# MoE expert loop: token gather split around the activation transposes, with one uniform loop over all experts and one extra gather per round

A Trainium2 kernel in raw Bass, reviewed for correctness before it was run.

## The reference

~~~python
import jax, jax.numpy as jnp
from jax import lax
import numpy as np
D_MODEL = 1024
BATCH = 1
SEQ = 128
DEPTH = 1
DEC_BATCH = 1
DEC_SEQ = 256
PAST_LEN = 128
GRID_W = 64
N_MIXERS = 2
N_SSM_LAYERS = (DEPTH + N_MIXERS - 1) // N_MIXERS
N_FNET_LAYERS = DEPTH // N_MIXERS
SSM_WIDTH = D_MODEL
SSM_GROUP = 16
SSM_GROUPS = SSM_WIDTH // SSM_GROUP
STATE_DIM = 64
FNET_GROUPS = 8
FNET_GROUP = D_MODEL // FNET_GROUPS
N_EXPERTS = 16
N_EXPERT_GROUPS = 4
EXPERTS_PER_GROUP = N_EXPERTS // N_EXPERT_GROUPS
TOP_K = 2
D_EXPERT = 1024
N_MOD = 6
EPS = 1e-6
DT_MIN = 1e-3
DT_MAX = 1e-1
kernel_name = "hybrid_s5_fnet_moe_diffusion_step"
def rms_norm(x, g):
    xf = x.astype(jnp.float32)
    y = xf * lax.rsqrt(jnp.mean(xf * xf, axis=-1, keepdims=True) + EPS)
    return (y * g.astype(jnp.float32)).astype(x.dtype)
def _linrec_combine(left, right):
    a1r, a1i, b1r, b1i = left
    a2r, a2i, b2r, b2i = right
    return (a2r * a1r - a2i * a1i,
            a2r * a1i + a2i * a1r,
            a2r * b1r - a2i * b1i + b2r,
            a2r * b1i + a2i * b1r + b2i)
def zoh_discretize(lam_re, lam_im, log_dt, b_re, b_im):
    f32 = jnp.float32
    lr = lam_re.astype(f32)
    li = lam_im.astype(f32)
    dt = jnp.exp(log_dt.astype(f32))[:, None]
    mag = jnp.exp(lr * dt)
    a_re = mag * jnp.cos(li * dt)
    a_im = mag * jnp.sin(li * dt)
    den = lr * lr + li * li
    nr = a_re - 1.0
    f_re = ((nr * lr + a_im * li) / den)[..., None]
    f_im = ((a_im * lr - nr * li) / den)[..., None]
    br = b_re.astype(f32)
    bi = b_im.astype(f32)
    return a_re, a_im, f_re * br - f_im * bi, f_re * bi + f_im * br
def ssm_scan(u_g, a_re, a_im, bb_re, bb_im, c_re, c_im, h0_re, h0_im, reverse):
    f32 = jnp.float32
    seq = u_g.shape[1]
    x_re = jnp.einsum("blgh,gph->blgp", u_g, bb_re)
    x_im = jnp.einsum("blgh,gph->blgp", u_g, bb_im)
    first, last = (-1, 0) if reverse else (0, -1)
    h0r = h0_re.astype(f32)
    h0i = h0_im.astype(f32)
    x_re = x_re.at[:, first].add(a_re * h0r - a_im * h0i)
    x_im = x_im.at[:, first].add(a_re * h0i + a_im * h0r)
    shape = (1, seq) + a_re.shape
    _, _, h_re, h_im = lax.associative_scan(
        _linrec_combine,
        (jnp.broadcast_to(a_re, shape), jnp.broadcast_to(a_im, shape), x_re, x_im),
        reverse=reverse, axis=1)
    y = (jnp.einsum("blgp,ghp->blgh", h_re, c_re.astype(f32))
         - jnp.einsum("blgp,ghp->blgh", h_im, c_im.astype(f32)))
    return y, h_re[:, last], h_im[:, last]
def ssm_mixer(h, w_in, lam_re, lam_im, log_dt, b_re, b_im, c_re, c_im, d_skip, w_glu,
              h0_re, h0_im):
    bsz, seq, _ = h.shape
    u = (h @ w_in).astype(jnp.float32)
    u_g = u.reshape(bsz, seq, SSM_GROUPS, SSM_GROUP)
    y = u * d_skip.astype(jnp.float32)
    fin_re, fin_im = [], []
    for d in range(2):
        a_re, a_im, bb_re, bb_im = zoh_discretize(lam_re[d], lam_im[d], log_dt[d],
                                                  b_re[d], b_im[d])
        y_d, f_re, f_im = ssm_scan(u_g, a_re, a_im, bb_re, bb_im, c_re[d], c_im[d],
                                   h0_re[:, d], h0_im[:, d], reverse=(d == 1))
        y = y + y_d.reshape(bsz, seq, SSM_WIDTH)
        fin_re.append(f_re)
        fin_im.append(f_im)
    val, gate = jnp.split(jax.nn.gelu(y).astype(h.dtype) @ w_glu, 2, axis=-1)
    return val * jax.nn.sigmoid(gate), jnp.stack(fin_re, axis=1), jnp.stack(fin_im, axis=1)
def fourier_mixer(h, w_out):
    bsz, seq, _ = h.shape
    u = h.astype(jnp.float32).reshape(bsz, seq, FNET_GROUPS, FNET_GROUP)
    f = jnp.fft.fft2(u, axes=(1, 3), norm="ortho")
    y = jnp.real(f).reshape(bsz, seq, D_MODEL).astype(h.dtype)
    return y @ w_out
def moe(h, router_w, router_b, w_gate, w_up, w_down):
    bsz, seq, dm = h.shape
    t = h.reshape(-1, dm)
    scores = jax.nn.sigmoid((t @ router_w).astype(jnp.float32))
    biased = scores + router_b.astype(jnp.float32)
    grp = biased.reshape(-1, N_EXPERT_GROUPS, EXPERTS_PER_GROUP)
    grp_score = lax.top_k(grp, TOP_K)[0].sum(-1)
    best = jnp.argmax(grp_score, axis=-1)
    mask = jnp.repeat(jax.nn.one_hot(best, N_EXPERT_GROUPS, dtype=jnp.bool_),
                      EXPERTS_PER_GROUP, axis=-1)
    _, top_idx = lax.top_k(jnp.where(mask, biased, -jnp.inf), TOP_K)
    top_w = jnp.take_along_axis(scores, top_idx, axis=-1)
    top_w = top_w / jnp.sum(top_w, axis=-1, keepdims=True)
    combine = jnp.einsum("nk,nke->ne", top_w,
                         jax.nn.one_hot(top_idx, N_EXPERTS, dtype=jnp.float32))
    g = jnp.einsum("nd,edf->nef", t, w_gate)
    u = jnp.einsum("nd,edf->nef", t, w_up)
    a = jax.nn.silu(g) * u * combine[:, :, None].astype(t.dtype)
    y = jnp.einsum("nef,efd->nd", a, w_down)
    return y.reshape(bsz, seq, dm)
def run_stream(x, cond, h0_re, h0_im, p):
    fin_re, fin_im = [], []
    for i in range(DEPTH):
        mod = (jax.nn.silu(cond) @ p["w_ada"][i] + p["b_ada"][i])[:, None, :]
        sh1, sc1, g1, sh2, sc2, g2 = jnp.split(mod, N_MOD, axis=-1)
        h = rms_norm(x, p["norm_mix"][i]) * (1 + sc1) + sh1
        j = i // N_MIXERS
        if i % N_MIXERS == 0:
            m, f_re, f_im = ssm_mixer(
                h, p["ssm_w_in"][j], p["ssm_lam_re"][j], p["ssm_lam_im"][j],
                p["ssm_log_dt"][j], p["ssm_b_re"][j], p["ssm_b_im"][j],
                p["ssm_c_re"][j], p["ssm_c_im"][j], p["ssm_d"][j], p["ssm_w_glu"][j],
                h0_re[:, j], h0_im[:, j])
            fin_re.append(f_re)
            fin_im.append(f_im)
        else:
            m = fourier_mixer(h, p["fnet_w_out"][j])
        x = x + g1 * m
        h = rms_norm(x, p["norm_ffn"][i]) * (1 + sc2) + sh2
        x = x + g2 * moe(h, p["router_w"], p["router_b"], p["moe_w_gate"][i],
                         p["moe_w_up"][i], p["moe_w_down"][i])
    return rms_norm(x, p["norm_final"]), jnp.stack(fin_re, axis=1), jnp.stack(fin_im, axis=1)
def setup_inputs(seed: int = 0) -> dict:
    key = jax.random.key(seed)
    ks = iter(jax.random.split(key, 40))
    f32 = jnp.float32
    def nrm(shape, scale):
        return scale * jax.random.normal(next(ks), shape, f32)
    st_shape = (DEC_BATCH, N_SSM_LAYERS, 2, SSM_GROUPS, STATE_DIM)
    n_idx = jnp.arange(STATE_DIM, dtype=f32)
    lam_shape = (N_SSM_LAYERS, 2, SSM_GROUPS, STATE_DIM)
    return {
        "x_prompt": nrm((BATCH, SEQ, D_MODEL), 1.0),
        "x_sample": nrm((DEC_BATCH, DEC_SEQ, D_MODEL), 1.0),
        "c": nrm((DEC_BATCH, D_MODEL), 1.0),
        "state_ssm_re": nrm(st_shape, 0.3),
        "state_ssm_im": nrm(st_shape, 0.3),
        "c_ctx": nrm((D_MODEL,), 1.0),
        "norm_mix": 1.0 + nrm((DEPTH, D_MODEL), 0.02),
        "norm_ffn": 1.0 + nrm((DEPTH, D_MODEL), 0.02),
        "w_ada": nrm((DEPTH, D_MODEL, N_MOD * D_MODEL), 0.5 * D_MODEL ** -0.5),
        "b_ada": nrm((DEPTH, N_MOD * D_MODEL), 0.02),
        "ssm_w_in": nrm((N_SSM_LAYERS, D_MODEL, SSM_WIDTH), D_MODEL ** -0.5),
        "ssm_lam_re": -0.5 + nrm(lam_shape, 0.01),
        "ssm_lam_im": jnp.pi * n_idx + nrm(lam_shape, 0.01),
        "ssm_log_dt": jax.random.uniform(next(ks), (N_SSM_LAYERS, 2, SSM_GROUPS), f32,
                                         np.log(DT_MIN), np.log(DT_MAX)),
        "ssm_b_re": nrm((N_SSM_LAYERS, 2, SSM_GROUPS, STATE_DIM, SSM_GROUP), (2 * SSM_GROUP) ** -0.5),
        "ssm_b_im": nrm((N_SSM_LAYERS, 2, SSM_GROUPS, STATE_DIM, SSM_GROUP), (2 * SSM_GROUP) ** -0.5),
        "ssm_c_re": nrm((N_SSM_LAYERS, 2, SSM_GROUPS, SSM_GROUP, STATE_DIM), STATE_DIM ** -0.5),
        "ssm_c_im": nrm((N_SSM_LAYERS, 2, SSM_GROUPS, SSM_GROUP, STATE_DIM), STATE_DIM ** -0.5),
        "ssm_d": nrm((N_SSM_LAYERS, SSM_WIDTH), 1.0),
        "ssm_w_glu": nrm((N_SSM_LAYERS, SSM_WIDTH, 2 * D_MODEL), SSM_WIDTH ** -0.5),
        "fnet_w_out": nrm((N_FNET_LAYERS, D_MODEL, D_MODEL), D_MODEL ** -0.5),
        "router_w": nrm((D_MODEL, N_EXPERTS), D_MODEL ** -0.5),
        "router_b": nrm((N_EXPERTS,), 0.01),
        "moe_w_gate": nrm((DEPTH, N_EXPERTS, D_MODEL, D_EXPERT), D_MODEL ** -0.5),
        "moe_w_up": nrm((DEPTH, N_EXPERTS, D_MODEL, D_EXPERT), D_MODEL ** -0.5),
        "moe_w_down": nrm((DEPTH, N_EXPERTS, D_EXPERT, D_MODEL), D_EXPERT ** -0.5),
        "norm_final": 1.0 + nrm((D_MODEL,), 0.02),
    }
def reference(x_prompt, x_sample, c, state_ssm_re, state_ssm_im, c_ctx,
              norm_mix, norm_ffn, w_ada, b_ada,
              ssm_w_in, ssm_lam_re, ssm_lam_im, ssm_log_dt, ssm_b_re, ssm_b_im,
              ssm_c_re, ssm_c_im, ssm_d, ssm_w_glu,
              fnet_w_out, router_w, router_b, moe_w_gate, moe_w_up, moe_w_down,
              norm_final):
    p = dict(norm_mix=norm_mix, norm_ffn=norm_ffn, w_ada=w_ada, b_ada=b_ada,
             ssm_w_in=ssm_w_in, ssm_lam_re=ssm_lam_re, ssm_lam_im=ssm_lam_im,
             ssm_log_dt=ssm_log_dt, ssm_b_re=ssm_b_re, ssm_b_im=ssm_b_im,
             ssm_c_re=ssm_c_re, ssm_c_im=ssm_c_im, ssm_d=ssm_d, ssm_w_glu=ssm_w_glu,
             fnet_w_out=fnet_w_out, router_w=router_w, router_b=router_b,
             moe_w_gate=moe_w_gate, moe_w_up=moe_w_up, moe_w_down=moe_w_down,
             norm_final=norm_final)
    zeros = jnp.zeros((x_prompt.shape[0], N_SSM_LAYERS, 2, SSM_GROUPS, STATE_DIM), jnp.float32)
    y_prompt, new_state_re, new_state_im = run_stream(x_prompt, c_ctx[None, :], zeros, zeros, p)
    y_sample, _, _ = run_stream(x_sample, c, state_ssm_re, state_ssm_im, p)
    return (y_prompt, y_sample, new_state_re, new_state_im)
_drawn_inputs = setup_inputs
def setup_inputs(seed=0):
    import zlib
    import numpy as np
    out = dict(_drawn_inputs(seed))
    spreads = {}
    factors = {'norm_mix': 3.237, 'ssm_lam_re': 14.291, 'norm_final': 7.795, 'norm_ffn': 3.336}
    for name, (base, spread) in spreads.items():
        noise = np.random.default_rng([zlib.crc32(name.encode()), seed]).standard_normal(out[name].shape)
        drawn = base * np.exp(spread * noise) if base else spread * noise
        out[name] = __import__('jax').numpy.asarray(drawn.astype(out[name].dtype))
    for name, factor in factors.items():
        out[name] = (out[name] * factor).astype(out[name].dtype)
    return out
~~~

## The kernel before

This version passed the check below.

Parts that the change does not touch are left out, as marked.

~~~python
from contextlib import ExitStack
import math
import concourse.bass as bass
from concourse import mybir
F32 = mybir.dt.float32
I32 = mybir.dt.int32
U32 = mybir.dt.uint32
ALU = mybir.AluOpType
ACT = mybir.ActivationFunctionType
AX = mybir.AxisListType
P = 128
D = 1024
KT = D // P
T_CTX, T_LAT = 128, 256
T = T_CTX + T_LAT
NT = T // P
G, GS, NS = 64, 16, 64
GP = G // 2
DG = 2 * GP
L = 4
CC, CL = T_CTX // L, T_LAT // L
C = CC + CL
CTX0, LAT0 = 1, CC + 3
CX = C + 4
SLOTS = CX
NP_V = L + 1
NE, NGRP, EPG = 16, 4, 4
FE = 1024
CAP = 96
TT = CAP // 32
ROUNDS = T // CAP
EPS = 1e-6
ADA_BANK = (0, 6, 7)
ADA_SLOTS = (0, 1, 2, 3, 8, 9, 10, 11)
OOB = 1 << 20
UNIT = 2048
NU = 12
MAGIC = 12582912.0
# ... lines 39 to 44 left out
PI_SAFE = 3.1415925
GLU_BANK = (2, 4, 0, 6, 2, 4)
PW_R, PW_I, FW_R, FW_I = 16, 20, 24, 28
EXP_C = [1.0 / 5040, 1.0 / 720, 1.0 / 120, 1.0 / 24, 1.0 / 6, 0.5, 1.0]
def build(nc, x_prompt, x_sample, c, state_re, state_im, c_ctx, norm_mix, norm_ffn, w_ada, b_ada,
          w_in, lam_re, lam_im, log_dt, b_re, b_im, c_re, c_im, ssm_d, w_glu, router_w, router_b,
          w_gate, w_up, w_down, norm_final, y_prompt, y_sample, new_re, new_im):
    y2_d = nc.dram_tensor("y2_scratch", [2 * T, D], F32, kind="Internal").ap()
    rows_d = nc.dram_tensor("ada_rows", [2, 2, 4, 512], F32, kind="Internal").ap()
    list_d = nc.dram_tensor("slot_list", [NE * T, 1], I32, kind="Internal").ap()
    ctx = ExitStack()
    with ctx:
        def sb(name, shape, dt=F32):
            return ctx.enter_context(nc.sbuf_tensor(name, shape, dt))
        def sem(name):
            return ctx.enter_context(nc.semaphore(name))
# ... lines 61 to 101 left out
        S = [sreg[:, d * (SLOTS - 2) * DG:d * (SLOTS - 2) * DG + (SLOTS - 2 + 2 * d) * DG].rearrange(
# ... lines 103 to 129 left out
        V = vreg[:, :].rearrange("p (g r k h) -> p g r k h", r=2, k=NP_V, h=GS)
# ... lines 131 to 164 left out
        ps = [ctx.enter_context(nc.psum_tensor(f"ps{i}", [P, 512], F32)) for i in range(8)]
# ... lines 166 to 198 left out
        st_list, st_out, st_scatter = (sem(n) for n in ("st_list", "st_out", "st_scatter"))
        unit_free, ld_idx, oh_ready, xt_ps, xt_ev, silu_done, prod_done, at_ps, at_ev, y_ev, y_sent = (
            sem(n) for n in ("unit_free", "ld_idx", "oh_ready", "xt_ps", "xt_ev", "silu_done", "prod_done",
                             "at_ps", "at_ev", "y_ev", "y_sent"))
        y_free, sidx_ready, dve_round = sem("y_free"), sem("sidx_ready"), sem("dve_round")
        ticks = [sem("send_tick"), y_free]
        flat_s = sreg[:, :]
        FS = (2 * SLOTS - 2) * DG
# ... lines 207 to 220 left out
        def _(sp):
# ... lines 222 to 309 left out
            for cond in range(2):
                load_rows(gate_rows[:, cond, :], cond, 2, 2, ld_g2)
            with sp.Fori(1, NE) as e:
                for u in range(NU):
                    sp.wait_ge(unit_free, e * NU + (u + 1 - NU))
                    load_unit(u, e)
            sp.wait_ge(y_sent, 16 * NE)
            v = sp.value_load(cmaxi[0:1, 0:1], min_val=0, max_val=T)
            with sp.If(v > CAP):
                with sp.Fori(1, ROUNDS) as r:
                    with sp.Fori(0, NE) as e:
                        for u in range(NU):
                            sp.wait_ge(unit_free, r * (NE * NU) + e * NU + (u + 1 - NU))
# ... lines 323 to 336 left out
        def _(pool):
# ... lines 338 to 381 left out
            for k in range(2):
                for t in range(NT):
                    pool.indirect_dma_start(out=list_d, out_offset=bass.IndirectOffsetOnAxis(
                        ap=sloti[:, k, t:t + 1], axis=0), in_=tokv[:, k, t:t + 1], in_offset=None,
                        bounds_check=NE * T - 1, oob_is_err=False).then_inc(st_scatter, 16)
            pool.wait_ge(st_scatter, 16 * 2 * NT)
            pool.dma_start(slots[0:CAP, :, :].rearrange("p e r -> p (e r)"),
                           list_d.rearrange("(p n) v -> p (n v)", p=CAP).bitcast(U32)).then_inc(ld_idx, 16)
            pool.wait_ge(ld_idx, 16)
            pool.wait_ge(dve_cmax, 1)
            last_row = pool.to_reg(2 * T - 1)
            def carry_waits(which, before):
                pool.wait_ge(ticks[which], before + 1)
                pool.tensor_tensor(pool_tick[:, which:which + 1], ident[0:1, 0:1], ident[0:1, 0:1], ALU.mult
                                   ).then_inc(ticks[which], 1)
            def send(e, rnd, it, count=None):
                pool.tensor_copy(sidx[0:CAP, :], slots[0:CAP, bass.ds(e, 1), bass.ds(rnd, 1)].rearrange(
                    "p a b -> p (a b)")).then_inc(sidx_ready, 1)
                pool.wait_ge(sidx_ready, it + 1)
                pool.wait_ge(y_ev, it * 12 + 24)
                carry_waits(0, it)
                def rows_out(n):
                    pool.indirect_dma_start(out=y2_d, out_offset=bass.IndirectOffsetOnAxis(
                        ap=sidx[0:n, 0:1], axis=0), in_=yrow[0:n, :], in_offset=None,
                        bounds_check=last_row, oob_is_err=False).then_inc(y_sent, 16)
                if count is None:
                    rows_out(CAP)
                else:
                    with pool.If(count > 64):
                        rows_out(CAP)
                    with pool.If(count <= 64):
                        rows_out(64)
                pool.wait_ge(y_sent, it * 16 + 16)
                carry_waits(1, it)
            for which in range(2):
                pool.sem_inc(ticks[which], 1)
            with pool.Fori(0, NE) as e:
                send(e, 0, e, pool.value_load(counts[0:1, bass.ds(e, 1)], min_val=0, max_val=T))
            v = pool.value_load(cmaxi[0:1, 0:1], min_val=0, max_val=T)
            with pool.If(v > CAP):
                with pool.Fori(1, ROUNDS) as r:
                    with pool.Fori(0, NE) as e:
                        send(e, r, r * NE + e)
            pool.nop()
        @block.scalar
        def _(act):
# ... lines 428 to 605 left out
            act.activation(route[:, 0], ps[6][:, 0:NT * NE].rearrange("p (t e) -> p t e", t=NT), ACT.Sigmoid
                           ).then_inc(act_score, 1)
            def expert(it):
                for t in range(TT):
                    act.wait_ge(unit_free, it * NU + KT)
                    act.activation(sg[:, t, :], ps[t][:, 0:256], ACT.Silu).then_inc(silu_done, 1)
                act.wait_ge(at_ps, it * TT + 2)
                act.activation(aT[:, 0:2, :, :], ps[7][:, :].rearrange("p (t c n) -> p t c n", t=2, c=2), ACT.Copy
                               ).then_inc(at_ev, 1)
                act.wait_ge(at_ps, it * TT + 3)
                act.activation(aT[:, 2, :, :], ps[4][:, 256:512].rearrange("p (c n) -> p c n", c=2), ACT.Copy
                               ).then_inc(at_ev, 1)
                act.wait_ge(unit_free, it * NU + NU)
                act.wait_ge(y_free, it + 1)
                for t in range(TT):
                    for j in range(2):
                        src = ps[3 + t // 2][32 * j:32 * j + 32, 256 * (t % 2):256 * (t % 2) + 256]
                        act.activation(yrow[32 * t:32 * t + 32, 256 * j:256 * j + 256], src, ACT.Copy
                                       ).then_inc(y_ev, 1)
            act.wait_ge(dve_cmax, 1)
            with act.Fori(0, NE) as e:
                expert(e)
            v = act.value_load(cmaxi[0:1, 0:1], min_val=0, max_val=T)
            with act.If(v > CAP):
                with act.Fori(1, ROUNDS) as r:
                    with act.Fori(0, NE) as e:
                        expert(r * NE + e)
            act.nop()
            def first_expert(t):
# ... lines 635 to 646 left out
        def _(pe):
            def ada_piece(n):
# ... lines 649 to 654 left out
                if b and k == 0:
                    pe.matmul(ps[ADA_BANK[b]][:, :], ident[:], ada[:, b, :], start=True, stop=False, skip_group_check=True)
                for j in range(4):
                    last = pe.matmul(ps[ADA_BANK[b]][32 * j:32 * j + 32, :], silu_c[:, k, :],
                                     src[:, j * 512:(j + 1) * 512], start=(n == 0), stop=(k == KT - 1),
                                     skip_group_check=True)
                last.then_inc(pe_ada, 1)
            pe.wait_ge(pool_const, 2)
# ... lines 663 to 666 left out
            for i in range(2):
                a = slice(64 * i, 64 * i + 64)
                for r in range(2):
                    pe.matmul(ps[4][a, r * DG:(r + 1) * DG], hnat[:, r, :], of_half(i), start=True, stop=True)
                for n, rows_in in enumerate((lnat[:, 0, :], lnat[:, 1, :], dtexp)):
                    last = pe.matmul(ps[7][a, n * DG:(n + 1) * DG], rows_in, of_half(i), start=True, stop=True)
            last.then_inc(pe_tr, 1)
            def transpose_bc(m):
                if m % 4 >= 2:
                    pe.wait_ge(act_bc, m - 1)
                for h in range(4 * (m % 4), 4 * (m % 4) + 4):
                    for r in range(2):
# ... lines 679 to 681 left out
                        for i in range(2):
                            last = pe.matmul(ps[(1 if m < 4 else 5) + m % 2][64 * i:64 * i + 64, c0:c0 + DG], lhs, of_half(i),
                                             start=True, stop=True)
                last.then_inc(pe_bc, 1)
            def transpose_x(t):
# ... lines 687 to 720 left out
            def transpose_W(batch):
                pe.wait_ge(dve_w, batch + 1)
                for w in range(4 * batch, 4 * batch + 4, 2):
                    if w >= 4:
                        pe.wait_ge(act_pt, w - 2)
                    for b in range(8):
                        for i in range(2):
                            for o in range(2):
                                last = pe.matmul(ps[w % 4 + i][64 * o:64 * o + 64, b * NS:(b + 1) * NS],
                                                 w_pow[64 * i:64 * i + 64, batch % 2, 2 * (8 * (w % 4 // 2) + b) + o, :, :
                                                       ].rearrange("p k h -> p (k h)"),
                                                 ident[64 * i:64 * i + 64, 64 * i:64 * i + 64], start=True, stop=True)
                    last.then_inc(pe_w, 2)
            def u_part(m):
# ... lines 735 to 770 left out
            for m in range(0, 32, 2):
# ... lines 772 to 775 left out
                for bi in range(2):
                    for r in range(2):
                        c0 = (2 * r + bi) * CX
                        for o in range(2):
                            a = slice(64 * o, 64 * o + 64)
                            for i in range(2):
                                g = 2 * (b0 + bi) + i
                                last = pe.matmul(ps[m % 8 + o][64 * i:64 * i + 64, c0:c0 + CX], pt[a, d, g, r, :],
                                                 uT[a, g, :], start=True, stop=True)
                last.then_inc(pe_p, 2)
            pe.wait_ge(act_p, 16)
# ... lines 787 to 790 left out
            def kernel_part(x):
                mq, m4 = divmod(x, 4)
                for d in range(2):
                    for r in range(2):
                        for q in range(4):
                            g = 4 * x + q
                            for i in range(2):
# ... lines 798 to 800 left out
                                pe.matmul(out[:, 48:112] if d == 0 else out[:, 0:64], b_disc[a, d, r, g, :], rhs,
                                          start=(m4 == 0 and d == 0 and r == 0), stop=True, skip_group_check=True)
                if m4 == 3:
                    for i in range(2):
                        for q in range(4):
                            a = slice(32 * q, 32 * q + 32)
                            last = pe.matmul(ps[2 * i + mq][32 * q:32 * q + 16, 0:448].rearrange(
                                "p (m w) -> p m w", w=112)[:, :, 48:64],
                                             i16[a, :], dskip[a, i, 4 * mq:4 * mq + 4, :], start=False, stop=True,
                                             skip_group_check=True)
                    last.then_inc(pe_k, 2)
            def lat_bank(f, i):
# ... lines 813 to 815 left out
            def y_inside(bank_of, blocks, first_col, cols):
                for n, b in enumerate(blocks):
                    for i in range(2):
                        g = 2 * b + i
                        for o in range(2):
                            a = slice(64 * o, 64 * o + 64)
                            last = pe.matmul(y_out(bank_of(i), i, n, o, cols), t_of[a, g % 4, g // 4, :],
                                             uT[a, g, first_col:first_col + cols],
                                             start=(n == 0), stop=False, skip_group_check=True)
                return last
            def y_state(bank_of, blocks, first_col, cols):
                for n, b in enumerate(blocks):
                    for d in range(2):
                        for r in range(2):
                            for i in range(2):
                                a = slice(64 * i, 64 * i + 64)
                                for o in range(2):
                                    g = 2 * b + o
                                    v = V[a, d * GP + g, r, 1 - d:5 - d, :].rearrange("p k h -> p (k h)")
                                    last = pe.matmul(y_out(bank_of(i), i, n, o, cols), v,
                                                     states_of(a, d, r, g, first_col - 1 + 2 * d, cols),
                                                     start=False, stop=(d == 1 and r == 1), skip_group_check=True)
                last.then_inc(pe_y, 2)
            def y_channels(k, bank, col, cols, y_of):
                for t in range(L):
                    for q in range(4):
                        last = pe.matmul(bank[32 * q:32 * q + 32, col + t * cols:col + (t + 1) * cols], pick[:, t, :],
                                         y_of(q % 2, 2 * k + q // 2), start=True, stop=True)
                return last
            pe.wait_ge(ld_rows, 16 * 6)
# ... lines 846 to 896 left out
                for k in range(4 * f, 4 * f + 4):
                    last = y_channels(k, lat_bank(f, k % 4 // 2), (k % 2) * 256, CL,
                                      lambda i, b: y_lat[:, b // 8, i, b % 8, :])
                    if k % 2:
                        last.then_inc(pe_yT, 1)
            pe.wait_ge(act_yT, 6)
            def transpose_h2(t):
                pe.wait_ge(dve_h2, t + 1)
                for m in (2 * t, 2 * t + 1):
                    k0 = 4 * (m % 2)
                    if m >= 2:
                        pe.wait_ge(act_h2T, m - 1)
                    for k in range(k0, k0 + 4):
                        last = pe.transpose(ps[(0 if t == 1 else 4) + m % 2][:, (k % 4) * P:(k % 4 + 1) * P],
                                            h2[:, t, k * P:(k + 1) * P], ident[:])
                    last.then_inc(pe_h2T, 1)
            def logits(t):
                if t == 0:
                    pe.wait_ge(ld_route, 48)
                pe.wait_ge(act_h2T, 2 * t + 2)
                for k in range(KT):
                    last = pe.matmul(ps[6][:, t * NE:(t + 1) * NE], h2T[:, k, t * P:(t + 1) * P], rw[:, k, :],
                                     start=(k == 0), stop=(k == KT - 1))
                last.then_inc(pe_logit, 1)
            for m in range(2, 6):
                if m >= 4:
                    pe.wait_ge(dve_x1, m - 3)
                if m == 5:
                    pe.wait_ge(act_h2T, 2)
                glu_part(m, tuple(range(4, KT)) + tuple(range(4)))
                if m == 4:
                    pe.wait_ge(dve_x1, 2)
                    transpose_h2(0)
            pe.wait_ge(dve_x1, 4)
            logits(0)
            transpose_h2(1)
            logits(1)
            transpose_h2(2)
            logits(2)
            pe.wait_ge(dve_mask, 1)
            pe.wait_ge(pool_late, 13)
            pe.matmul(ps[7][:, 0:(NT + 1) * NE], tri[:, 1, :], earlier, start=True, stop=False, skip_group_check=True)
            last = pe.matmul(ps[7][:, 0:NT * NE], tri[:, 0, :], route[:, 20].rearrange("p t e -> p (t e)"),
                             start=False, stop=True, skip_group_check=True)
            last.then_inc(pe_pos, 1)
            def gather_x(nth):
                pe.wait_ge(oh_ready, nth + 1)
                for k in range(KT):
                    bank, col = (ps[5], k) if k < 5 else (ps[6], k - 5)
                    for t in range(NT):
                        last = pe.matmul(bank[:, col * CAP:(col + 1) * CAP], h2[:, t, k * P:(k + 1) * P],
                                         onehot[:, t, :], start=(t == 0), stop=(t == NT - 1))
                last.then_inc(xt_ps, 1)
            def expert(it, last_of_round, tiles):
                pe.wait_ge(xt_ev, it * 2 + 2)
                pe.wait_ge(prod_done, it * TT + TT)
                for k in range(KT):
                    pe.wait_ge(ld_unit[k], it * 32 + 32)
                    w = ring[:, k, :].rearrange("p (a n) -> p a n", a=2)
                    for t in range(tiles):
                        for j in range(4):
                            last = pe.matmul(ps[t][32 * j:32 * j + 32, :], xgT[:, k, 32 * t:32 * t + 32],
                                             w[:, :, 256 * j:256 * j + 256], start=(k == 0), stop=(k == KT - 1))
                    last.then_inc(unit_free, 1)
                if not last_of_round:
                    gather_x(it + 1)
                for t in range(tiles):
                    pe.wait_ge(prod_done, it * TT + (TT + t + 1))
                    if t == 2:
                        pe.wait_ge(y_ev, it * 12 + 12)
                    for c2 in range(2):
                        out = ps[7][:, 256 * t + P * c2:256 * t + P * c2 + P] if t < 2 else \
                            ps[4][:, 256 + P * c2:256 + P * c2 + P]
                        last = pe.transpose(out, act_a[:, t, c2 * P:(c2 + 1) * P], ident[:])
                    last.then_inc(at_ps, 1 if t < tiles - 1 else 1 + TT - tiles)
                pe.wait_ge(at_ev, it * 2 + 2)
                pe.wait_ge(y_ev, it * 12 + 12)
                for kk in range(KT):
                    j, c2 = kk // 2, kk % 2
                    if c2 == 0:
                        pe.wait_ge(ld_unit[KT + j], it * 32 + 32)
                    for t in range(tiles):
                        for dj in range(4):
                            last = pe.matmul(ps[3 + t // 2][32 * dj:32 * dj + 32, 256 * (t % 2):256 * (t % 2) + 256],
                                             aT[:, t, c2, 32 * j:32 * j + 32],
                                             ring[:, KT + j, c2 * D + 256 * dj:c2 * D + 256 * dj + 256],
                                             start=(kk == 0 and t != 1), stop=(kk == KT - 1),
                                             skip_group_check=True)
                    if c2 == 1:
                        last.then_inc(unit_free, 1)
            def expert_by_count(e, last_of_round):
                n = pe.value_load(counts[0:1, bass.ds(e, 1)], min_val=0, max_val=T)
                with pe.If(n > 64):
                    expert(e, last_of_round, TT)
                with pe.If(n <= 64):
                    expert(e, last_of_round, 2)
            gather_x(0)
            pe.wait_ge(dve_cmax, 1)
            with pe.Fori(0, NE - 1) as e:
                expert_by_count(e, False)
            expert_by_count(NE - 1, True)
            v = pe.value_load(cmaxi[0:1, 0:1], min_val=0, max_val=T)
            with pe.If(v > CAP):
                with pe.Fori(1, ROUNDS) as r:
                    gather_x(r * NE)
                    with pe.Fori(0, NE - 1) as e:
                        expert(r * NE + e, False, TT)
                    expert(r * NE + NE - 1, True, TT)
            pe.nop()
        @block.vector
        def _(dve):
            n = [0]
            def step(ins, wait=True):
                n[0] += 1
                ins.then_inc(dve_done, 1)
                if wait:
                    dve.wait_ge(dve_done, n[0])
            tt, ts, stt, cp = dve.tensor_tensor, dve.tensor_scalar, dve.scalar_tensor_tensor, dve.tensor_copy
            dve.wait_ge(ld_lam, 16 * 5)
            cp(dtexp, dtnat.to_broadcast((P, NS))).then_inc(dve_dt, 1)
            X, N_, R_, Q_ = (tab[:, i, :] for i in (0, 1, 2, 3))
            LR, LI, DT, MAG = (tab[:, i, :] for i in (9, 10, 11, 12))
            intv = tab[:, 4, :].bitcast(I32)
            dve.wait_ge(pe_tr, 2)
            step(cp(LR, ps[7][:, 0:DG]), False)
            step(cp(LI, ps[7][:, DG:2 * DG]), False)
            step(cp(X, ps[7][:, P:P + DG]))
            def exp_of(out):
                step(ts(N_, X, LOG2E, MAGIC, ALU.mult, ALU.add))
                step(ts(N_, N_, -MAGIC, None, ALU.add))
                step(ts(N_, N_, -126.0, 127.0, ALU.max, ALU.min))
                step(stt(R_, N_, -LN2_HI, X, ALU.mult, ALU.add))
                step(stt(R_, N_, -LN2_LO, R_, ALU.mult, ALU.add))
                step(ts(R_, R_, -88.0, 1.0, ALU.max, ALU.min))
                step(ts(Q_, R_, EXP_C[0], None, ALU.mult))
                for coef in EXP_C[1:]:
                    step(stt(Q_, Q_, coef, R_, ALU.add, ALU.mult))
                step(ts(Q_, Q_, 1.0, None, ALU.add))
                step(ts(N_, N_, 127.0, 8388608.0, ALU.add, ALU.mult))
                step(cp(intv, N_))
                step(tt(out, Q_, tab[:, 4, :], ALU.mult))
            exp_of(DT)
            TH = tab[:, 13, :]
            step(tt(TH, LI, DT, ALU.mult))
            step(ts(N_, TH, INV_2PI, MAGIC, ALU.mult, ALU.add))
            step(ts(N_, N_, -MAGIC, None, ALU.add))
            step(stt(TH, N_, -TP1, TH, ALU.mult, ALU.add))
            step(stt(TH, N_, -TP2, TH, ALU.mult, ALU.add))
            step(stt(TH, N_, -TP3, TH, ALU.mult, ALU.add))
            step(ts(tab[:, 5, :], TH, -PI_SAFE, PI_SAFE, ALU.max, ALU.min))
            step(stt(R_, tab[:, 5, :], -1.0, tab[:, 5, :], ALU.mult, ALU.max))
            ts(tab[:, 6, :], R_, -1.0, math.pi / 2, ALU.mult, ALU.add).then_inc(dve_trig, 1)
            dve.wait_ge(dve_trig, 1)
# ... lines 1050 to 1055 left out
            dve.wait_ge(act_trig, 2)
            def powers_of(first, k):
                return tab[:, first + k - 1, :]
            AR, AI = powers_of(PW_R, 1), powers_of(PW_I, 1)
            step(tt(AR, MAG, tab[:, 8, :], ALU.mult), False)
# ... lines 1061 to 1070 left out
            def settle(t4, k, wait):
                step(tt(powers_of(PW_R, k), t4[0], t4[1], ALU.subtract), False)
                step(tt(powers_of(PW_I, k), t4[2], t4[3], ALU.add), wait)
            first = times(1, 1)
            dve.wait_ge(dve_done, n[0])
            settle(*first, True)
            second, third = times(2, 1), times(2, 2)
            dve.wait_ge(dve_done, n[0])
            settle(*second, False)
            settle(*third, True)
            step(cp(a4r[:], powers_of(PW_R, L)), False)
            step(cp(a4i[:, 1, :], powers_of(PW_I, L)), False)
            step(ts(a4i[:, 0, :], powers_of(PW_I, L), -1.0, None, ALU.mult), False)
            NR, DEN = tab[:, 6, :], tab[:, 13, :]
            FR, FI = tab[:, FW_R, :], tab[:, FW_I, :]
            step(ts(NR, AR, -1.0, None, ALU.add), False)
            step(tt(X, LR, LR, ALU.mult), False)
            step(tt(N_, LI, LI, ALU.mult))
# ... lines 1089 to 1135 left out
            def w_rest(b):
                d, r = divmod(b, 2)
                product(part, FW_I, 2 * d - 1, d, braw[:, 1 - r], True)
                (plus if r else minus)(w_pow[:, r]).then_inc(dve_w, 1)
                dve.wait_ge(dve_w, b + 1)
# ... lines 1141 to 1157 left out
            def v_part(d, r):
                to = V[:, d * GP:(d + 1) * GP, r, 1 - d:5 - d]
                product(to, PW_R, 1 - 2 * d, d, craw[:, r], False)
                product(part, PW_I, 1 - 2 * d, d, craw[:, 1 - r], True)
                (negated if r else minus)(to).then_inc(dve_v, 1)
                dve.wait_ge(dve_v, 2 * d + r + 1)
# ... lines 1164 to 1207 left out
            for k in range(CL - 1):
                if k == CC:
                    dve.wait_ge(dve_done, prev[0])
                    dve.sem_inc(dve_scan, 1)
                live = [st for st in range(2) if k < (CC, CL - 1)[st]]
                f = [CTX0 + k, LAT0 + k]
                b = [CTX0 + CC - 1 - k, LAT0 + CL - 1 - k]
                mark = {}
                for st in live:
# ... lines 1217 to 1219 left out
                    step(tt(tb[0], A4R, chunk_states(f[st] - 1, b[st] + 1, False), ALU.mult), False)
                    step(tt(tb[1], A4I, chunk_states(f[st] - 1, b[st] + 1, True), ALU.mult), False)
                    mark[st] = n[0]
                for x in range(2):
# ... lines 1224 to 1229 left out
            dve.wait_ge(dve_done, n[0])
            dve.sem_inc(dve_scan, 1)
            dve.wait_ge(act_ada, 2)
            stt(ada[0:64, 2, :], ada[0:64, 2, :], 1.0, gains[0:64, :], ALU.add, ALU.mult).then_inc(dve_ada, 1)
# ... lines 1234 to 1290 left out
            first_max(mb, route[:, 12, :, 0:1], route[:, 13], rank, (P, NT, NE), oh[0])
            step(stt(mb, oh[0], -2e30, mb, ALU.mult, ALU.add))
            first_max(mb, route[:, 14, :, 0:1], route[:, 15], rank, (P, NT, NE), oh[1])
            mask = route[:, 20]
            step(tt(mask, oh[0], oh[1], ALU.add))
            step(cp(earlier[:, NE:2 * NE], mask[:, 0, :]), False)
            step(tt(earlier[:, 2 * NE:3 * NE], mask[:, 0, :], mask[:, 1, :], ALU.add))
            tt(earlier[:, 3 * NE:4 * NE], earlier[:, 2 * NE:3 * NE], mask[:, 2, :], ALU.add).then_inc(dve_mask, 1)
            for k in range(2):
                step(tt(route[:, 16 + k], sc, oh[k], ALU.mult))
                step(dve.tensor_reduce(cmb[:, k, :], route[:, 16 + k], AX.X, ALU.add))
            wsum = route[:, 18, 0, 0:NT]
            step(tt(wsum, cmb[:, 0, :], cmb[:, 1, :], ALU.add))
            step(dve.reciprocal(wsum, wsum))
            for k in range(2):
                step(tt(cmb[:, k, :], cmb[:, k, :], wsum, ALU.mult))
            dve.wait_ge(pe_pos, 1)
            place = ps[7][:, 0:NT * NE].rearrange("p (t e) -> p t e", t=NT)
            step(stt(posm, place, 1.0, route[:, 20], ALU.add, ALU.mult))
            step(ts(posm, posm, -1.0, None, ALU.add))
            def find_tokens(e):
                tt(onehot, posm[:, :, bass.ds(e, 1)].to_broadcast((P, NT, CAP)),
                   slot_no.rearrange("p (a n) -> p a n", a=1).to_broadcast((P, NT, CAP)), ALU.is_equal
                   ).then_inc(oh_ready, 1)
            find_tokens(0)
            step(cp(counts[:], ps[7][:, NT * NE:(NT + 1) * NE]))
            step(dve.tensor_reduce(cmax[:], ps[7][:, NT * NE:(NT + 1) * NE], AX.X, ALU.max))
            cp(cmaxi[:], cmax[:]).then_inc(dve_cmax, 1)
            rnd = route[:, 18]
            step(ts(rnd, place, float(CAP), None, ALU.is_ge))
            for k in range(2, ROUNDS):
                step(stt(rnd, place, float(k * CAP), rnd, ALU.is_ge, ALU.add))
            step(stt(route[:, 21], place, float(NE * ROUNDS), e_slot, ALU.mult, ALU.add))
            step(stt(route[:, 21], rnd, float(1 - CAP * NE * ROUNDS), route[:, 21], ALU.mult, ALU.add))
            for k in range(2):
                step(tt(route[:, 22 + k], route[:, 21], oh[k], ALU.mult))
                step(dve.tensor_reduce(route[:, 19, k, 0:NT], route[:, 22 + k], AX.X, ALU.add))
                ins = cp(sloti[:, k, :], route[:, 19, k, 0:NT])
                if k == 0:
                    step(ins)
            ins.then_inc(dve_slot, 1)
            def evict_x(nth):
                dve.wait_ge(xt_ps, nth + 1)
                cp(xgT[:, 0:5, :], ps[5][:, 0:5 * CAP].rearrange("p (k n) -> p k n", k=5)).then_inc(xt_ev, 1)
                cp(xgT[:, 5:8, :], ps[6][:, 0:3 * CAP].rearrange("p (k n) -> p k n", k=3)).then_inc(xt_ev, 1)
            def expert(it, last_of_round, next_but_one):
                for t in range(TT):
                    dve.wait_ge(silu_done, it * TT + (t + 1))
                    tt(act_a[:, t, :], sg[:, t, :], ps[t][:, 256:512], ALU.mult).then_inc(prod_done, 1)
                if not last_of_round:
                    evict_x(it + 1)
                if next_but_one is not None:
                    find_tokens(next_but_one)
                dve.wait_ge(unit_free, it * NU + NU)
                dve.wait_ge(y_free, it + 1)
                for t in range(TT):
                    for j in range(2, 4):
                        src = ps[3 + t // 2][32 * j:32 * j + 32, 256 * (t % 2):256 * (t % 2) + 256]
                        cp(yrow[32 * t:32 * t + 32, 256 * j:256 * j + 256], src).then_inc(y_ev, 1)
            dve.sem_inc(prod_done, TT)
            dve.sem_inc(y_ev, 12)
            evict_x(0)
            find_tokens(1)
            with dve.Fori(0, NE - 2) as e:
                expert(e, False, e + 2)
            expert(NE - 2, False, None)
            expert(NE - 1, True, None)
            v = dve.value_load(cmaxi[0:1, 0:1], min_val=0, max_val=T)
            with dve.If(v > CAP):
                with dve.Fori(1, ROUNDS) as r:
                    ts(posm, posm, float(-CAP), None, ALU.add).then_inc(dve_round, 1)
                    dve.wait_ge(dve_round, r)
                    find_tokens(0)
                    evict_x(r * NE)
                    find_tokens(1)
                    with dve.Fori(0, NE - 2) as e:
                        expert(r * NE + e, False, e + 2)
                    expert(r * NE + NE - 2, False, None)
                    expert(r * NE + NE - 1, True, None)
            dve.nop()
            dve.wait_ge(ld_g2, 32)
            def combine(t):
                dve.wait_ge(act_mo, t + 1)
                step(stt(m_out[:, t, :], y2c[:, 1, t, :], cmb[:, 1, t:t + 1], m_out[:, t, :], ALU.mult, ALU.add))
                step(tt(m_out[:, t, :], m_out[:, t, :], gate_rows[:, 1 if t else 0, :], ALU.mult))
                tt(x1[:, t, :], x1[:, t, :], m_out[:, t, :], ALU.add).then_inc(dve_x2, 1)
            def mean_square(t):
                dve.wait_ge(act_sq, 2 * NT + t + 1)
                ts(stat[:, 4 + t:5 + t], stat[:, t:t + 1], 1.0 / D, EPS, ALU.mult, ALU.add).then_inc(dve_ms, 1)
            def final_norm(t):
                dve.wait_ge(act_rt, 2 + NT + t)
                step(dve.reciprocal(stat[:, 4 + t:5 + t], stat[:, 4 + t:5 + t]))
                stt(yo[:, t, :], x1[:, t, :], stat[:, 4 + t:5 + t], gfin, ALU.mult, ALU.mult).then_inc(dve_out, 1)
            combine(0)
            combine(1)
            mean_square(0)
            combine(2)
            mean_square(1)
            final_norm(0)
            mean_square(2)
            final_norm(1)
            final_norm(2)
_INS = ["x_prompt", "x_sample", "c", "state_ssm_re", "state_ssm_im", "c_ctx", "norm_mix", "norm_ffn",
        "w_ada", "b_ada", "ssm_w_in", "ssm_lam_re", "ssm_lam_im", "ssm_log_dt", "ssm_b_re", "ssm_b_im",
        "ssm_c_re", "ssm_c_im", "ssm_d", "ssm_w_glu", "router_w", "router_b", "moe_w_gate", "moe_w_up",
        "moe_w_down", "norm_final"]
_OUTS = [("y_prompt", (1, T_CTX, D)), ("y_sample", (1, T_LAT, D)),
         ("new_re", (1, 1, 2, G, NS)), ("new_im", (1, 1, 2, G, NS))]
def kernel(**inputs):
    import numpy as np
    import concourse.bacc as bacc
    from concourse.bass_utils import run_bass_kernel_spmd
    nc = bacc.Bacc("TRN2", target_bir_lowering=False, num_devices=1)
    arrays, args = {}, []
    for name in _INS:
        a = np.ascontiguousarray(inputs[name])
        arrays[f"in_{name}"] = a
        args.append(nc.dram_tensor(f"in_{name}", a.shape, mybir.dt.from_np(a.dtype), kind="ExternalInput").ap())
    for name, shape in _OUTS:
        args.append(nc.dram_tensor(f"out_{name}", shape, F32, kind="ExternalOutput").ap())
    build(nc, *args)
    r = run_bass_kernel_spmd(nc, [arrays], core_ids=[0])
    return tuple(r.results[0][f"out_{name}"] for name, _ in _OUTS)
~~~

## The change

The tensor engine's gather of the next expert's tokens is cut in two. Blocks 0–4 run while the SiLU products are made, and blocks 5–7 run while the transposed activations are evicted, so the engine idles less. The special last expert disappears: every trip gathers ahead, one surplus gather and eviction ends each round, and the vector engine adds one `oh_ready` count to let it through. The counters `oh_ready`, `xt_ps` and `xt_ev` therefore advance by NE+1 gathers per round under a separate index `nth`, and the short-count body comes first.

~~~diff
--- before.py
+++ after.py
@@ -938,18 +938,20 @@
             pe.matmul(ps[7][:, 0:(NT + 1) * NE], tri[:, 1, :], earlier, start=True, stop=False, skip_group_check=True)
             last = pe.matmul(ps[7][:, 0:NT * NE], tri[:, 0, :], route[:, 20].rearrange("p t e -> p (t e)"),
                              start=False, stop=True, skip_group_check=True)
             last.then_inc(pe_pos, 1)
-            def gather_x(nth):
-                pe.wait_ge(oh_ready, nth + 1)
-                for k in range(KT):
+            def gather_x(nth, first, end):
+                if first == 0:
+                    pe.wait_ge(oh_ready, nth + 1)
+                for k in range(first, end):
                     bank, col = (ps[5], k) if k < 5 else (ps[6], k - 5)
                     for t in range(NT):
                         last = pe.matmul(bank[:, col * CAP:(col + 1) * CAP], h2[:, t, k * P:(k + 1) * P],
                                          onehot[:, t, :], start=(t == 0), stop=(t == NT - 1))
-                last.then_inc(xt_ps, 1)
-            def expert(it, last_of_round, tiles):
-                pe.wait_ge(xt_ev, it * 2 + 2)
+                if end == KT:
+                    last.then_inc(xt_ps, 1)
+            def expert(it, nth, tiles):
+                pe.wait_ge(xt_ev, nth * 2 + 2)
                 pe.wait_ge(prod_done, it * TT + TT)
                 for k in range(KT):
                     pe.wait_ge(ld_unit[k], it * 32 + 32)
                     w = ring[:, k, :].rearrange("p (a n) -> p a n", a=2)
@@ -957,10 +959,9 @@
                         for j in range(4):
                             last = pe.matmul(ps[t][32 * j:32 * j + 32, :], xgT[:, k, 32 * t:32 * t + 32],
                                              w[:, :, 256 * j:256 * j + 256], start=(k == 0), stop=(k == KT - 1))
                     last.then_inc(unit_free, 1)
-                if not last_of_round:
-                    gather_x(it + 1)
+                gather_x(nth + 1, 0, 5)
                 for t in range(tiles):
                     pe.wait_ge(prod_done, it * TT + (TT + t + 1))
                     if t == 2:
                         pe.wait_ge(y_ev, it * 12 + 12)
@@ -968,8 +969,9 @@
                         out = ps[7][:, 256 * t + P * c2:256 * t + P * c2 + P] if t < 2 else \
                             ps[4][:, 256 + P * c2:256 + P * c2 + P]
                         last = pe.transpose(out, act_a[:, t, c2 * P:(c2 + 1) * P], ident[:])
                     last.then_inc(at_ps, 1 if t < tiles - 1 else 1 + TT - tiles)
+                gather_x(nth + 1, 5, KT)
                 pe.wait_ge(at_ev, it * 2 + 2)
                 pe.wait_ge(y_ev, it * 12 + 12)
                 for kk in range(KT):
                     j, c2 = kk // 2, kk % 2
@@ -983,26 +985,23 @@
                                              start=(kk == 0 and t != 1), stop=(kk == KT - 1),
                                              skip_group_check=True)
                     if c2 == 1:
                         last.then_inc(unit_free, 1)
-            def expert_by_count(e, last_of_round):
+            gather_x(0, 0, KT)
+            pe.wait_ge(dve_cmax, 1)
+            with pe.Fori(0, NE) as e:
                 n = pe.value_load(counts[0:1, bass.ds(e, 1)], min_val=0, max_val=T)
+                with pe.If(n <= 64):
+                    expert(e, e, 2)
                 with pe.If(n > 64):
-                    expert(e, last_of_round, TT)
-                with pe.If(n <= 64):
-                    expert(e, last_of_round, 2)
-            gather_x(0)
-            pe.wait_ge(dve_cmax, 1)
-            with pe.Fori(0, NE - 1) as e:
-                expert_by_count(e, False)
-            expert_by_count(NE - 1, True)
+                    expert(e, e, TT)
             v = pe.value_load(cmaxi[0:1, 0:1], min_val=0, max_val=T)
             with pe.If(v > CAP):
                 with pe.Fori(1, ROUNDS) as r:
-                    gather_x(r * NE)
-                    with pe.Fori(0, NE - 1) as e:
-                        expert(r * NE + e, False, TT)
-                    expert(r * NE + NE - 1, True, TT)
+                    pe.wait_ge(xt_ev, r * (2 * NE + 2))
+                    gather_x(r * (NE + 1), 0, KT)
+                    with pe.Fori(0, NE) as e:
+                        expert(r * NE + e, r * (NE + 1) + e, TT)
             pe.nop()
         @block.vector
         def _(dve):
             n = [0]
@@ -1332,14 +1331,13 @@
             def evict_x(nth):
                 dve.wait_ge(xt_ps, nth + 1)
                 cp(xgT[:, 0:5, :], ps[5][:, 0:5 * CAP].rearrange("p (k n) -> p k n", k=5)).then_inc(xt_ev, 1)
                 cp(xgT[:, 5:8, :], ps[6][:, 0:3 * CAP].rearrange("p (k n) -> p k n", k=3)).then_inc(xt_ev, 1)
-            def expert(it, last_of_round, next_but_one):
+            def expert(it, nth, next_but_one):
                 for t in range(TT):
                     dve.wait_ge(silu_done, it * TT + (t + 1))
                     tt(act_a[:, t, :], sg[:, t, :], ps[t][:, 256:512], ALU.mult).then_inc(prod_done, 1)
-                if not last_of_round:
-                    evict_x(it + 1)
+                evict_x(nth + 1)
                 if next_but_one is not None:
                     find_tokens(next_but_one)
                 dve.wait_ge(unit_free, it * NU + NU)
                 dve.wait_ge(y_free, it + 1)
@@ -1351,23 +1349,25 @@
             dve.sem_inc(y_ev, 12)
             evict_x(0)
             find_tokens(1)
             with dve.Fori(0, NE - 2) as e:
-                expert(e, False, e + 2)
-            expert(NE - 2, False, None)
-            expert(NE - 1, True, None)
+                expert(e, e, e + 2)
+            dve.sem_inc(oh_ready, 1)
+            expert(NE - 2, NE - 2, None)
+            expert(NE - 1, NE - 1, None)
             v = dve.value_load(cmaxi[0:1, 0:1], min_val=0, max_val=T)
             with dve.If(v > CAP):
                 with dve.Fori(1, ROUNDS) as r:
                     ts(posm, posm, float(-CAP), None, ALU.add).then_inc(dve_round, 1)
                     dve.wait_ge(dve_round, r)
                     find_tokens(0)
-                    evict_x(r * NE)
+                    evict_x(r * (NE + 1))
                     find_tokens(1)
                     with dve.Fori(0, NE - 2) as e:
-                        expert(r * NE + e, False, e + 2)
-                    expert(r * NE + NE - 2, False, None)
-                    expert(r * NE + NE - 1, True, None)
+                        expert(r * NE + e, r * (NE + 1) + e, e + 2)
+                    dve.sem_inc(oh_ready, 1)
+                    expert(r * NE + NE - 2, r * (NE + 1) + NE - 2, None)
+                    expert(r * NE + NE - 1, r * (NE + 1) + NE - 1, None)
             dve.nop()
             dve.wait_ge(ld_g2, 32)
             def combine(t):
                 dve.wait_ge(act_mo, t + 1)
~~~

## The check

The check is the build for the chip, then a run in the instruction-level simulator with its race detector on. The run must end, and the outputs must be finite and agree with the reference within bounds. The ways it can end:

A. it passes
B. a data race: two accesses to the same memory (SBUF, PSUM or DRAM) that nothing orders, a PSUM bank conflict among them
C. a semaphore race: a wait that different increments can meet, or an increment or clear that is not ordered with a wait and can change what the wait sees
D. deadlock or hang: instructions wait on each other for ever, whether the build finds the cycle, the simulator stops, or the run times out
E. NaN or inf turns up in an output or on the way
F. wrong values: finite, but they differ from the reference by more than the check allows
G. a read of memory that was never written or still holds another tile's data, or an access out of bounds
H. the build refuses the kernel: no space, an operand or instruction that the hardware rules do not allow, or a check of the builder such as low-precision accumulation
I. the chip stops the program with an error

## The review, before the run

**Counts, NE = 16.**
- `oh_ready`: `find_tokens(0)`, `find_tokens(1)` and 14 loop trips give 16, and `dve.sem_inc(oh_ready, 1)` makes 17. The gathers are nth 0..16, waiting for 1..17. Round r starts at 17r and `gather_x(r * (NE + 1), 0, KT)` waits for 17r+1.
- `xt_ps`: only the half with `end == KT` increments, so 17 per round against `evict_x(0..16)`.
- `xt_ev`: two per eviction, so 34 per round. `pe.wait_ge(xt_ev, r * (2 * NE + 2))` covers the surplus eviction before the next round overwrites ps[5] and ps[6]. `nth * 2 + 2` gives 34r+2e+2, which is right.
- `unit_free`, `prod_done`, `at_ps`, `at_ev`, `y_ev` and `y_free` still run on `it` and are unchanged.

**PSUM.** Blocks 0–4 lie wholly in ps[5] (480 columns) and 5–7 in ps[6] (288 columns), so the split falls on a bank boundary. The transposes between the halves use ps[7] and ps[4]. Each column group finishes before the next `start=True`, so clearing the bank's bits harms nothing. The previous eviction of both banks is covered by the `xt_ev` wait at the head of `expert`. DVE reads them only after `xt_ps`, raised after both halves.

**SBUF reuse.** `evict_x(nth + 1)` overwrites `xgT` after `xt_ps`, hence after the gate/up matmuls that read it. `find_tokens` rewrites `onehot` only after that eviction, so after the second half has read it. The surplus gather reads the one-hot of expert 15, which is initialised. Its eviction precedes DVE's last `yrow` copies, so later work behind `y_sent` stays behind it.

**Deadlock.** DVE makes all three products before it waits for `xt_ps`, so the transposes between the halves can proceed. ACT's eviction needs only `at_ps`. The surplus count is given before `expert(NE - 2, ...)`, so gather 16 cannot starve. Exactly one of the two `If` bodies runs per trip, so their order is harmless.

**Numerics.** Operands and accumulation order are unchanged; the surplus gather's result is never used.

**Least trusted place: `dve.sem_inc(oh_ready, 1)`.** All other increments of `oh_ready` hang on the `tt` in `find_tokens` and fire when it completes. This one is a bare semaphore operation. The Trainium skill's "PSUM — Partial Sum Buffer" page says such operations run on the sequencer, which waits only for earlier work to be dispatched.

Trip e = 13 issues `find_tokens(15)`, the 16th increment. DVE then waits for `unit_free` ≥ 168 and `y_free` ≥ 14, dispatches six copies and leaves the loop for the `sem_inc`. PE's expert 13 needed only `oh_ready` ≥ 15 for gather 14, and `y_free` 14 comes from send 12. Neither wait proves that `find_tokens(15)` has finished, and DVE never waits on `oh_ready` or on those copies.

PE's gather 15 waits for `oh_ready` ≥ 16. Fifteen completed searches plus the bare increment also reach 16, so the wait can be met while `onehot` for expert 15 is still being written. In practice the search ends long before, so values would be right, but no wait orders the two increments.

Elsewhere the code avoids this direction. `dve.sem_inc(dve_scan, 1)` follows a wait on `dve_done`. The bare increments of `prod_done`, `y_ev` and the pool ticks come before any instruction increment of the same semaphore. The one doubt is whether the detector treats a bare increment as completing in order behind its engine; if so, the kernel passes. The same pattern recurs in the overflow rounds.

An increment after a wait for the 16th count, or one placed after `evict_x(NE - 1)`, would close the gap.

Chances: A 40%, B 6%, C 45%, D 3%, E 1%, F 2%, G 1%, H 2%, I 0%.

Forecast: C

## The result

The version failed with a semaphore race.

~~~text
SemaphoreRace: PE (I-3493) waits for semaphore $227 oh_ready >= 16, which can be met by DVE (I-5403) (incremented it to 16) and also by DVE (I-5426) (incremented it to 17): on hardware the wait may pass after either.
~~~

## The repair

A later version passed the same check. Against the failing version:

~~~diff
--- before.py
+++ after.py
@@ -1326,53 +1326,53 @@
                 step(dve.tensor_reduce(route[:, 19, k, 0:NT], route[:, 22 + k], AX.X, ALU.add))
                 ins = cp(sloti[:, k, :], route[:, 19, k, 0:NT])
                 if k == 0:
                     step(ins)
             ins.then_inc(dve_slot, 1)
             def evict_x(nth):
                 dve.wait_ge(xt_ps, nth + 1)
                 cp(xgT[:, 0:5, :], ps[5][:, 0:5 * CAP].rearrange("p (k n) -> p k n", k=5)).then_inc(xt_ev, 1)
                 cp(xgT[:, 5:8, :], ps[6][:, 0:3 * CAP].rearrange("p (k n) -> p k n", k=3)).then_inc(xt_ev, 1)
-            def expert(it, nth, next_but_one):
+            def expert(it, nth, next_but_one, last_of_round=False):
                 for t in range(TT):
                     dve.wait_ge(silu_done, it * TT + (t + 1))
                     tt(act_a[:, t, :], sg[:, t, :], ps[t][:, 256:512], ALU.mult).then_inc(prod_done, 1)
                 evict_x(nth + 1)
                 if next_but_one is not None:
                     find_tokens(next_but_one)
+                elif not last_of_round:
+                    dve.sem_inc(oh_ready, 1)
                 dve.wait_ge(unit_free, it * NU + NU)
                 dve.wait_ge(y_free, it + 1)
                 for t in range(TT):
                     for j in range(2, 4):
                         src = ps[3 + t // 2][32 * j:32 * j + 32, 256 * (t % 2):256 * (t % 2) + 256]
                         cp(yrow[32 * t:32 * t + 32, 256 * j:256 * j + 256], src).then_inc(y_ev, 1)
             dve.sem_inc(prod_done, TT)
             dve.sem_inc(y_ev, 12)
             evict_x(0)
             find_tokens(1)
             with dve.Fori(0, NE - 2) as e:
                 expert(e, e, e + 2)
-            dve.sem_inc(oh_ready, 1)
             expert(NE - 2, NE - 2, None)
-            expert(NE - 1, NE - 1, None)
+            expert(NE - 1, NE - 1, None, True)
             v = dve.value_load(cmaxi[0:1, 0:1], min_val=0, max_val=T)
             with dve.If(v > CAP):
                 with dve.Fori(1, ROUNDS) as r:
                     ts(posm, posm, float(-CAP), None, ALU.add).then_inc(dve_round, 1)
                     dve.wait_ge(dve_round, r)
                     find_tokens(0)
                     evict_x(r * (NE + 1))
                     find_tokens(1)
                     with dve.Fori(0, NE - 2) as e:
                         expert(r * NE + e, r * (NE + 1) + e, e + 2)
-                    dve.sem_inc(oh_ready, 1)
                     expert(r * NE + NE - 2, r * (NE + 1) + NE - 2, None)
-                    expert(r * NE + NE - 1, r * (NE + 1) + NE - 1, None)
+                    expert(r * NE + NE - 1, r * (NE + 1) + NE - 1, None, True)
             dve.nop()
             dve.wait_ge(ld_g2, 32)
             def combine(t):
                 dve.wait_ge(act_mo, t + 1)
                 step(stt(m_out[:, t, :], y2c[:, 1, t, :], cmb[:, 1, t:t + 1], m_out[:, t, :], ALU.mult, ALU.add))
                 step(tt(m_out[:, t, :], m_out[:, t, :], gate_rows[:, 1 if t else 0, :], ALU.mult))
                 tt(x1[:, t, :], x1[:, t, :], m_out[:, t, :], ALU.add).then_inc(dve_x2, 1)
             def mean_square(t):
                 dve.wait_ge(act_sq, 2 * NT + t + 1)
~~~

## Which parts matter

Each of these was run through the same check:

- only the part of the repair at lines 1335 to 1335 (from `def expert(it, nth, next_but_one):`) of the failing version: failed with a semaphore race, as before
- the repair without its part at lines 1342 to 1342 (from `dve.wait_ge(unit_free, it * NU + NU)`) of the failing version: deadlocked ("DeadlockException: Deadlock detected! / simulate(): machine quiescent with 43 timeline(s) still parked — deadlock: /   core 0 I-279: parked on SemWait { wait: SyncWait { sync_type: semaphore, id: 235, ant_name: Some("y_sent"), wait_mode: sem_ge_imm, wait_value: Some(256), wait_reg: None }, receive_overhead_ns: 0 }")
- the repair without its part at lines 1354 to 1356 (from `dve.sem_inc(oh_ready, 1)`) of the failing version: failed with a semaphore race, as before
- the repair without its part at lines 1367 to 1369 (from `dve.sem_inc(oh_ready, 1)`) of the failing version: passed the check

## Why

**The fault.** In the first round `oh_ready` is raised 17 times. `find_tokens(0)` and `find_tokens(1)` give 1 and 2. The 14 trips of `with dve.Fori(0, NE - 2) as e:` give 3 to 16, so the 16th comes from `find_tokens(15)` in trip e = 13. The 17th is the bare `dve.sem_inc(oh_ready, 1)` after the loop.

On PE, `pe.wait_ge(oh_ready, nth + 1)` asks for 16 in gather 15, which expert 14 calls as `gather_x(nth + 1, 0, 5)`. The message names this wait, the increment to 16 and the increment to 17.

**Why both can meet it.** Every first-round search from `find_tokens(1)` on keeps a safe distance. `find_tokens(k)` raises count k+1 and is issued after `evict_x(k - 1)`. That eviction waits for `xt_ps` ≥ k, which gather k−1 raises after its own wait for count k has passed. So increment k+1 never precedes the wait for k.

By that rule increment 17 belongs after `evict_x(15)`. It was placed after trip 13, whose eviction is `evict_x(14)`, one eviction early.

Nothing else orders it. Trip 13 then waits for `unit_free` ≥ 168 and `y_free` ≥ 14. PE's expert 13 needed only count 15, and `y_free` 14 comes from send 12. Neither shows that `find_tokens(15)` has completed. A bare increment is not tied to its completion, so 15 searches plus the bare increment also make 16.

**The repair.** The curing change has two halves: the new `elif not last_of_round:` with its `dve.sem_inc(oh_ready, 1)`, and the removal of the increment after the first-round loop.
- In `expert(NE - 2, NE - 2, None)` the new increment follows `evict_x(15)`. The chain is `find_tokens(15)` completes, PE's wait for 16, gather 15, `xt_ps` = 16, DVE's wait, increment 17. By the code's waits this is real order, not a silenced check.
- The surplus gather stays safe. PE's expert 15 first waits for `xt_ev` ≥ 32, so eviction 15 has finished with ps[5] and ps[6].

**What the partial runs show.**
- The new parameter alone fails as before.
- Leaving the old increment after the first-round loop fails as before, even with the new one present. That run also left `expert(NE - 1, NE - 1, None)` without its `True`, so expert 15 raises a further count.
- Without the new increment the count stops at 16 and the kernel deadlocks. In PE's code `gather_x(nth + 1, 0, 5)` stands before expert 15's transposes and down projection. In DVE's code `evict_x(16)` stands before the last waits and `yrow` copies. PE waits for count 17 from DVE, and DVE waits for `xt_ps` 17 from PE. The last send never happens, so `y_sent` never reaches 256 = 16 * NE. SP's `sp.wait_ge(y_sent, 16 * NE)` wants that value and fits the parked wait, though the message does not name the engine. The last send's own wait wants it too, but Pool is held before it at `pool.wait_ge(y_ev, it * 12 + 24)`.
- Without the change in the overflow rounds the kernel passes, so those lines had no part in this failure. The likely reason is that `v > CAP` was false, for if taken the branch would hold the same early increment. By reading, those lines are needed there.

`last_of_round=True` keeps `expert(NE - 1, ...)` from raising an 18th count that would put later rounds one ahead. It was not run alone.

**Not settled.** The repair keeps a bare `sem_inc`, so the check accepts a bare increment in the new place. Whether an engine-attached increment in the old place would pass was not run. Nor is it shown that the overflow rounds work after the repair.

## On a chip

It could do harm: the Trainium skill's "PSUM — Partial Sum Buffer" page says a sequencer-only increment waits for earlier work to be dispatched, not completed, so gather 15 could read `onehot` while expert 15's search is still writing it and gather wrong tokens. By the code that window is narrow, since expert 13's down projection and expert 14's gate and up matmuls normally outlast the search. No run shown measures it on a chip.

## The review in hindsight

The review was right in letter and cause. The deciding step was to ask what proves that `find_tokens(15)` has finished when the bare increment fires, and to follow each wait in between: "PE's expert 13 needed only `oh_ready` ≥ 15 for gather 14, and `y_free` 14 comes from send 12." It then named the wait for 16 and the sum "fifteen completed searches plus the bare increment"; the wait and the two increments match the tool's message, which does not spell out the sum.

Its second suggested cure, an increment "placed after `evict_x(NE - 1)`", is where the repair puts it. Its first, a wait for the 16th count, was not run.

One thing would have made the case firmer. The review rests on the increment being a bare sequencer operation and leaves open whether the detector orders it behind the engine. Comparing the placement with `find_tokens` shows that each search after the first follows the eviction that proves the previous count was consumed, while the new increment comes one eviction early.

Its remark that the pattern recurs in the overflow rounds holds by reading, but the run without that part passed, so the check did not expose it.

## What to carry to other kernels

When a change adds an increment to a counting semaphore, find the wait for the previous value and name the chain that shows that wait has already passed, or show that the increments it counts land first. Here the existing increments had such a chain through `xt_ps`, and the added one came one eviction before it. With no wait or drain before it that covers them, a semaphore operation on the sequencer does not show that earlier engine instructions have completed. A right total is not enough: the early increment raced, and leaving it out deadlocked.
